# A change to a kernel

A Trainium2 kernel in Tile. Each change is traced through the code before it is run; then its result is given, and at the end why.

## The inputs

From the reference program:

~~~python
D_MODEL = 1024
BATCH = 1
SEQ = 4096
DEPTH = 1
DEC_BATCH = 1
DEC_SEQ = 32
PAST_LEN = 1024
CHUNK = 64
Q_BLOCK = 128
MIX_WIDTH = D_MODEL
ATTN_WIDTH = MIX_WIDTH // 2
POOL_WIDTH = MIX_WIDTH - ATTN_WIDTH
N_HEADS = 4
HEAD_DIM = ATTN_WIDTH // (2 * N_HEADS)
ROT_DIM = HEAD_DIM // 4
ROPE_THETA = 500000.0
POOL_WINDOWS = (2, 4, 8, 16)
N_POOL_GROUPS = len(POOL_WINDOWS)
POOL_GC = POOL_WIDTH // N_POOL_GROUPS
POOL_HIST = max(POOL_WINDOWS) - 1
IN_WIDTH = 4 * ATTN_WIDTH + 2 * POOL_WIDTH
NORM_EPS = 1e-6
SUBLN_EPS = 1e-5
NEG_INF = -1e30
kernel_name = "hybrid_diffattn_pool_stream_step"
_drawn_inputs = setup_inputs
def setup_inputs(seed: int = 0) -> dict:
    key = jax.random.key(seed)
    ks = jax.random.split(key, 18)
    nrm = jax.random.normal
    f32 = jnp.float32
    return {
        "x_prompt": nrm(ks[0], (BATCH, SEQ, D_MODEL), f32),
        "x_sample": nrm(ks[1], (DEC_BATCH, DEC_SEQ, D_MODEL), f32),
        "cache_k": nrm(ks[2], (DEPTH, DEC_BATCH, PAST_LEN, N_HEADS, 2 * HEAD_DIM), f32),
        "cache_v": nrm(ks[3], (DEPTH, DEC_BATCH, PAST_LEN, N_HEADS, 2 * HEAD_DIM), f32),
        "state_pool": nrm(ks[4], (DEPTH, DEC_BATCH, POOL_HIST, POOL_WIDTH), f32),
        "norm_g": 1.0 + 0.05 * nrm(ks[5], (DEPTH, D_MODEL), f32),
        "w_in": nrm(ks[6], (DEPTH, D_MODEL, IN_WIDTH), f32) * D_MODEL ** -0.5,
        "lambda_q1": 0.1 * nrm(ks[7], (DEPTH, HEAD_DIM), f32),
        "lambda_k1": 0.1 * nrm(ks[8], (DEPTH, HEAD_DIM), f32),
        "lambda_q2": 0.1 * nrm(ks[9], (DEPTH, HEAD_DIM), f32),
        "lambda_k2": 0.1 * nrm(ks[10], (DEPTH, HEAD_DIM), f32),
        "subln_g": 1.0 + 0.05 * nrm(ks[11], (DEPTH, 2 * HEAD_DIM), f32),
        "w_pool": nrm(ks[12], (DEPTH, N_POOL_GROUPS, POOL_GC, POOL_GC), f32) * POOL_GC ** -0.5,
        "pool_scale": 1.0 + 0.05 * nrm(ks[13], (DEPTH, POOL_WIDTH), f32),
        "w_out": nrm(ks[14], (DEPTH, MIX_WIDTH, D_MODEL), f32) * MIX_WIDTH ** -0.5,
        "final_g": 1.0 + 0.05 * nrm(ks[15], (D_MODEL,), f32),
    }
def setup_inputs(seed=0):
    import zlib
    import numpy as np
    out = dict(_drawn_inputs(seed))
    spreads = {}
    factors = {'lambda_q1': 26.296,
     'lambda_k1': 40.864,
     'lambda_q2': 32.935,
     'lambda_k2': 50.616,
     'subln_g': 3.386,
     'pool_scale': 3.444}
    for name, (base, spread) in spreads.items():
        noise = np.random.default_rng([zlib.crc32(name.encode()), seed]).standard_normal(out[name].shape)
        drawn = base * np.exp(spread * noise) if base else spread * noise
        out[name] = __import__('jax').numpy.asarray(drawn.astype(out[name].dtype))
    for name, factor in factors.items():
        out[name] = (out[name] * factor).astype(out[name].dtype)
    return out
~~~

## The kernel

This version passes the check below. Parts that the changes do not touch are left out, as marked.

~~~python
import math
from contextlib import ExitStack
import numpy as np
import concourse.bacc as bacc
import concourse.bass as bass
import concourse.tile as tile
from concourse import mybir
from concourse.bass_utils import run_bass_kernel_spmd
F32 = mybir.dt.float32
F32R = mybir.dt.float32r
BF16 = mybir.dt.bfloat16
AF = mybir.ActivationFunctionType
# ... lines 13 to 15 left out
DRAM = bass.MemoryType.DRAM
P = 128
D = 1024
NK = D // P
SEQ = 4096
DEC = 32
PAST = 1024
TOK = SEQ + DEC
NB = SEQ // P
# ... lines 25 to 30 stand in the diff
NEG = -1e30
SAMPLE_AT = 40
LAG = 6
FILL = 1.25
UNIT = 2
LAST = [7, 6, 31, 30, 5, 4, 29, 28, 3, 2, 27, 26, 1, 0, 25, 24, 23, 22, 8, 9, 21, 20, 19, 18, 17, 16, 15, 14, 13, 12, 11, 10]
FIRST = [7, 6, 5, 4, 15, 14, 13, 12, 31, 30, 0, 1, 29, 28, 2, 3, 27, 26, 25, 24, 23, 22, 8, 9, 21, 20, 10, 11, 19, 18, 17, 16]
FILL0 = 1.6
# ... lines 39 to 46 stand in the diff
def attention_chunks(nk):
    full, rem = divmod(nk, 1024)
    out = []
    if rem:
        pad, pieces = 0, [max(rem, 256)]
        if rem == 640:
            pad, pieces = 128, [384, 256]
        elif rem > 512:
            pieces = [512, rem - 512]
        out.append((full * 1024, rem, pad, pieces))
    for g in range(full):
        out.append((g * 1024, 1024, 0, [512, 512]))
    return out
def encoder(tc, a, o):
    nc = tc.nc
    V, S, G, T = nc.vector, nc.scalar, nc.gpsimd, nc.tensor
    dma = nc.sync.dma_start
    rdma = nc.gpsimd.dma_start
    with ExitStack() as es:
        def pool(name, bufs, **kw):
            return es.enter_context(tc.tile_pool(name=name, bufs=bufs, reuse_waits="tile", **kw))
        const = pool("const", 1)
        big = pool("big", 1)
        mid = pool("mid", 16)
        st = pool("st", 4)
# ... lines 72 to 78 stand in the diff
        gp_scr = dram.tile([2, 4, P, TOK], F32R, name="gp_scr")
        x_scr = dram.tile([TOK, D], F32, name="x_scr")
        w_scr = dram.tile([2, P, 8, D], F32R, name="w_scr")
        o_scr = dram.tile([TOK, NH * P], F32, name="o_scr")
        def m_tile(shape, dt=F32, name="m"):
            return mid.tile(shape, dt, tag="m", name=name)
        def b_tile(i, shape, name="b"):
            return big.tile(shape, F32R, tag=f"big{i}", name=name)
        def s_tile(shape, dt=F32, name="s"):
            return sm.tile(shape, dt, tag="s", name=name)
        def t_tile(shape, name):
            return tiny.tile(shape, F32, name=name)
        def split(hi, lo, src):
            S.copy(hi, src)
            V.tensor_sub(lo, src, hi)
        def mm3(ps, lh, ll, rh, rl, first, last):
            T.matmul(ps, lh, rh, start=first, stop=False)
            T.matmul(ps, lh, rl, start=False, stop=False)
            T.matmul(ps, ll, rh, start=False, stop=last)
        one = pool("one", 1, space=PSUM)
        two = pool("two", 3, space=PSUM)
        def p2_tile(name):
# ... lines 101 to 107 stand in the diff
            width = sum(c1 - c0 for c0, c1 in cols)
            w = []
            for k in range(NK):
                if k % 2 == 0:
# ... lines 112 to 118 stand in the diff
                    x += c1 - c0
                hi, lo = w[k][0][:, :width], w[k][1][:, :width]
                S.activation(hi, stg[:, :width], AF.Copy, scale=scale[:, k:k + 1])
                V.scalar_tensor_tensor(lo, stg[:, :width], scale[:, k:k + 1], hi.bitcast(F32),
                                       op0=ALU.mult, op1=ALU.subtract)
            return w
        gcol = const.tile([P, NK], F32, name="gcol")
        dma(gcol, a["gcol"])
        ident = const.tile([P, P], F32, name="ident")
        early = ExitStack()
# ... lines 129 to 137 stand in the diff
        def square(out, src, m, x, h):
            S.activation(out[:m], src, AF.Square, scale=SHRINK, accum_out=sqs[:m, x, h:h + 1])
        lamv = const.tile([P, 1], F32, name="lamv")
        shift = const.tile([P, 1], F32, name="shift")
        def lam_in():
            lv = s_tile([P, 4, 64], name="lv")
            dma(lv, a["lam"])
            lpr = s_tile([P, 2, 64], name="lpr")
            V.tensor_mul(lpr, lv[:, 0::2, :], lv[:, 1::2, :])
            lsum = t_tile([P, 2], "lsum")
            V.tensor_reduce(lsum, lpr, axis=AX.X, op=ALU.add)
            lexp = t_tile([P, 2], "lexp")
            S.activation(lexp, lsum, AF.Exp)
            V.tensor_sub(lamv, lexp[:, 1:2], lexp[:, 0:1])
            V.tensor_scalar_add(lamv, lamv, -LAM_INIT)
# ... lines 153 to 281 stand in the diff
            wph = econst.tile([P, 4, P], F32R, name="wph")
            wpl = econst.tile([P, 4, P], F32R, name="wpl")
            wps = s_tile([P, 4, P], name="wps")
            dma(wps, a["w_pool"].rearrange("g c d -> c g d"))
            split(wph, wpl, wps)
            icnt = econst.tile([P, 4, 16], F32, name="icnt")
            dma(icnt, a["icnt"])
            hist = econst.tile([P, 4, 16], F32, name="hist")
            G.memset(hist, 0.0)
# ... lines 291 to 318 stand in the diff
                w = ws[wi]
                for k in range(NK):
                    mm3(ps[:, :n], w[k][0][:, i * P:(i + 1) * P], w[k][1][:, i * P:(i + 1) * P],
                        xh[k][:, :n], xl[k][:, :n], k == 0, k == NK - 1)
                return ps
            def gate(sp, ps):
                t0, n, bc, xh, xl = sp
                z = s_tile([P, 512], name="z")
                V.tensor_mul(z[:, :n], ps[:, :n], bc[:, :n])
                t = s_tile([P, 512], name="t")
                S.activation(t[:, :n], z[:, :n], AF.Tanh, scale=0.5)
                V.scalar_tensor_tensor(z[:, :n], t[:, :n], 1.0, z[:, :n], op0=ALU.add, op1=ALU.mult)
                return z
            def windows(sp, ps, i):
                t0, n, bc, xh, xl = sp
                npr = min(n, SEQ - t0)
                h_ = s_tile([P, 512], F32R, name="mh")
                l_ = s_tile([P, 512], F32R, name="ml")
                segs = [(0, npr, hist)] + ([(npr, n, shist)] if n > npr else [])
                for c0, c1, pre in segs:
                    w = c1 - c0
                    u = s_tile([P, 528], name="u")
                    V.tensor_copy(u[:, 0:16], pre[:, i])
                    V.tensor_mul(u[:, 16:16 + w], ps[:, c0:c1], bc[:, c0:c1])
                    if pre is hist:
                        V.tensor_copy(hist[:, i], u[:, w:w + 16])
                    if t0 + n == TOK:
                        lt = etiny.tile([P, 16], F32, name="lt")
                        V.tensor_copy(lt, u[:, w:w + 16])
                        ends.append(("pool_prompt" if pre is hist else "pool_sample", i, lt))
                    cur = u
                    for s in range(i + 1):
                        sh, lo = 1 << s, (2 << s) - 1
                        nx = s_tile([P, 528], name="win")
                        V.tensor_add(nx[:, lo:16 + w], cur[:, lo:16 + w], cur[:, lo - sh:16 + w - sh])
                        cur = nx
                    V.scalar_tensor_tensor(u[:, 16:16 + w], cur[:, 16:16 + w], 1.0 / WINDOWS[i], u[:, 16:16 + w],
                                           op0=ALU.mult, op1=ALU.subtract) if t0 else first_mean(cur, u, w, i)
# ... lines 357 to 362 left out
            def pool_out(sp, i, mean, g):
                t0, n, bc, xh, xl = sp
                h_, l_ = mean
                ps = p1_tile("tp", "mps")
                mm3(ps[:, :n], wph[:, i], wpl[:, i], h_[:, :n], l_[:, :n], True, True)
                V.tensor_mul(g[:, :n], ps[:, :n], g[:, :n])
                hi = s_tile([P, 512], F32R, name="ph")
                lo = s_tile([P, 512], F32R, name="pl")
# ... lines 371 to 375 left out
                while ends:
                    key, i, lt = ends.pop(0)
                    lps = p1_tile("av", "lps")
# ... lines 379 to 386 left out
            nxt = span_in(*spans[0])
            ws = yield
            def channel(sp, x):
                kind, wi, i = order[x]
                ps = channels(ws, sp, wi, i)
# ... lines 392 to 408 left out
            def out_weights(k, n):
                r = slice(n * 512, (n + 1) * 512)
                stg, hi, lo = s_tile([P, 512], name="wst"), s_tile([P, 512], F32R, name="wh"), s_tile([P, 512], F32R, name="wl")
# ... lines 412 to 416 left out
            for si in range(len(spans) - 2):
                sp = nxt
                for x in range(12):
# ... lines 420 to 422 left out
                    if x == 3:
                        nxt = span_in(*spans[si + 1])
            sps = [nxt, span_in(*spans[-1])]
# ... lines 426 to 428 left out
            def last():
# ... lines 430 to 435 left out
        def attention_phase(first, filler, weights_in):
            class Row:
# ... lines 438 to 446 left out
                def soft(self, j, g, sc, w):
                    nm, last, ref = self.nm, g == self.ng - 1, self.ref[:, j:j + 1]
# ... lines 449 to 463 left out
                def stats(self):
# ... lines 465 to 476 left out
                    else:
                        V.reciprocal(self.inv, l[:, :, 0])
                        V.scalar_tensor_tensor(self.c, l[:, 0], self.inv[:, 1:2], lamv, op0=ALU.mult, op1=ALU.mult)
                def rescale(self, g):
                    if g < self.ng - 1 and g not in self.scaled:
                        self.scaled.add(g)
                        p = self.p[0][g][:, :self.chunks[g][1]]
                        S.activation(p, p, AF.Copy, scale=self.d[:, 0, g:g + 1])
                def combine(self, g, w):
                    self.rescale(g)
                    p1, p2 = self.p[0][g], self.p[1][g]
                    V.scalar_tensor_tensor(p1[:, :w], p2[:, :w], self.c[:, g:g + 1], p1[:, :w],
                                           op0=ALU.mult, op1=ALU.add)
            def transposed(blocks):
                tp = p1_tile("tp", "tp").rearrange("p (i t) -> p i t", i=4)
                for i, blk in enumerate(blocks):
                    T.transpose(tp[:blk.shape[1], i], blk, ident)
                at = s_tile([P, 4, P], name="at")
                n, r = len(blocks), blocks[0].shape[1]
                S.copy(at[:r, :n], tp[:r, :n])
                return at
            kv = {}
            slots, spare = {}, [7]
            def load_keys(h, g, after=None):
                if h == 0:
                    slots[h, g] = (0, 4, 5, 6)[g]
                else:
                    slots[h, g] = spare.pop(0)
                t = b_tile(slots[h, g], [P, 3, 1024], "kv")
                if after is not None:
                    pace(t[0:1, :, 0:1], after[0:1, 0:1].unsqueeze(1).to_broadcast([1, 3, 1]))
                for l in range(2):
                    rdma(t[l * 64:(l + 1) * 64, 0:2], k_scr[h, l, :, :, g * 1024:(g + 1) * 1024].rearrange("j d t -> d j t"))
                dma(t[:, 2].rearrange("p (b e) -> p b e", e=P).bitcast(F32), v_scr[h, :, g * 8:(g + 1) * 8])
                kv[h, g] = t
            qts = {}
            def load_q(h, qb):
                qb -= qb % 2
                if (h, qb // 2) in qts:
# ... lines 516 to 523 stand in the diff
                    super().__init__(attention_chunks((qb + 1) * P), None)
                    self.h, self.qb = h, qb
                    self.masked = 0 if (qb + 1) % 8 else self.ng - 1
                    self.av, self.blk = None, 0
                def tiles(self):
                    return [(j, g) for g in range(self.ng) for j in range(2)]
                def tile(self, j, g):
                    k0, w, pad, pieces = self.chunks[g]
                    qt = qts[self.h, self.qb // 2]
                    q0 = (self.qb % 2) * P
                    sc = p2_tile("sc")
                    off = pad
                    keys = kv[self.h, k0 // 1024][:, j]
                    kk = k0 % 1024
                    for pw in pieces:
                        for x in range(2):
                            T.matmul(sc[:, off:off + pw], qt[:, x, j, q0:q0 + P], keys[:, kk:kk + pw],
                                     start=x == 0, stop=x == 1)
                        off += pw
                        kk += pw
                    if k0 + w == (self.qb + 1) * P and g == self.masked:
                        V.memset(sc[0:64, pad + w - 64:pad + w], NEG)
                    self.soft(j, g, sc[:, pad:pad + w], w)
                def value(self, kb):
                    return kv[self.h, kb // 8][:, 2, kb % 8 * P:kb % 8 * P + P].bitcast(F32)
                def groups(self):
                    out = []
                    for g in [self.ng - 1] + list(range(self.ng - 1)):
# ... lines 552 to 554 left out
                def transpose(self, g, x, n):
                    if x == 0:
                        self.combine(g, self.chunks[g][1])
                    self.at = transposed([self.p[0][g][:, (x + i) * P:(x + i + 1) * P] for i in range(n)])
                def apply(self, g, x, n):
                    if self.av is None:
                        self.av = p1_tile("av", "av")
                    for i in range(n):
                        kb = self.chunks[g][0] // P + x + i
                        T.matmul(self.av[:, 0:P], self.at[:, i], self.value(kb), start=self.blk == 0,
                                 stop=self.blk == self.qb)
                        self.blk += 1
                    if self.blk > self.qb:
                        ot = tiny.tile([P, P], F32, name="ot", bufs=3)
                        V.tensor_scalar(ot, self.av[:, 0:P], self.inv[:, 0:1], CLIP, op0=ALU.mult, op1=ALU.min)
                        V.tensor_scalar_max(ot, ot, -CLIP)
                        dma(o_scr[self.qb * P:(self.qb + 1) * P, self.h * P:(self.h + 1) * P], ot)
                        squares.append([3, ot, LAST.index(self.qb), self.h])
            class SampleRow(Row):
                def __init__(self):
                    super().__init__([(0, PAST, 0, None), (PAST, DEC, 0, None)], None)
                    self.av, self.h, self.qb = None, -1, -1
                    self.ks = []
                    self.qz = [m_tile([P, NH, 2, P], F32R, name="qz") for _ in range(2)]
                    self.kn = s_tile([P, NH, 2, DEC], F32R, name="kn")
                    qs = s_tile([P, NH, 2, 2, DEC], name="qs")
                    ksm = s_tile([P, NH, 2, DEC], name="ksm")
# ... lines 582 to 589 stand in the diff
                        V.memset(self.qz[j].bitcast(F32), 0.0)
                        for h in range(NH):
                            V.tensor_copy(self.qz[j][:, h, :, h * DEC:(h + 1) * DEC], qs[:, h, :, j])
                def keys(self, i):
                    j, h = divmod(i, NH)
                    kc = m_tile([P, PAST], name="kc")
                    for half in range(2):
                        dma(kc[half * 64:(half + 1) * 64, :], a["ckT"][h, j * 64:(j + 1) * 64, :])
                    ks = m_tile([P, PAST], F32R, name="ks")
                    S.copy(ks, kc)
                    V.tensor_sub(ks[64:128], kc[64:128], ks[64:128])
                    self.ks.append(ks)
                def tile(self, j, g):
                    sc = p2_tile("sc")
                    for h in range(NH):
                        if g == 0:
                            ks = self.ks.pop(0)
                            cuts = [(0, 512), (512, 1024)]
                        else:
                            ks = self.kn[:, h, j]
                            cuts = [(0, DEC)]
                        for x in range(2):
                            for c0, c1 in cuts:
                                T.matmul(sc[:, c0:c1], self.qz[j][:, h, x], ks[:, c0:c1],
                                         start=h == 0 and x == 0, stop=h == 3 and x == 1)
                    w = self.chunks[g][1]
                    self.soft(j, g, sc[:, :w], w)
                def groups(self):
                    return [(0, 0, 4), (0, 4, 4), (1, 0, 1)]
                def transpose(self, g, x, n):
                    if x == 0:
                        self.combine(g, self.chunks[g][1])
                    w = P if g == 0 else DEC
                    self.at = transposed([self.p[0][g][:, (x + i) * P:(x + i) * P + w] for i in range(n)])
                def apply(self, g, x, n):
                    if self.av is None:
                        self.av = p1_tile("av", "av")
                    for i in range(n):
                        vc = s_tile([P, 512], name="vc")
                        if g == 0:
                            dma(vc, a["cv"][(x + i) * P:(x + i + 1) * P, :])
                            T.matmul(self.av, self.at[:, i], vc, start=x + i == 0, stop=False)
                        else:
                            dma(vc[:DEC].rearrange("t (h e) -> t h e", h=NH),
# ... lines 634 to 644 left out
            def step(tile=None):
                for s in squares:
                    s[0] -= 1
                while squares and (squares[0][0] < 0 or not (waiting or flight)):
                    _, ot, x, h = squares.pop(0)
                    square(sink, ot, P, x, h)
                due = waiting and (tile is None or waiting[0][0] <= clock[0])
                if due:
                    _, row, grp = waiting.pop(0)
# ... lines 654 to 680 left out
            loads = [(h, g) for h in range(1, NH) for g in range(4)]
# ... lines 682 to 735 left out
        def out_weights(half, slots, tiles, after=None):
# ... lines 737 to 748 left out
        class PoolPart:
# ... lines 750 to 762 left out
            def load(self):
                b = self.seq.pop(0)
                t0, m = b * P, (P if b < NB else DEC)
                hl = st.tile([P, 2, 4, P], F32R, tag="st", name="hl")
                rdma(hl[:, :, :, :m].rearrange("p l c t -> p (l c) t"),
                     gp_scr[:, :, :, t0:t0 + m].rearrange("l c p t -> p (l c) t"))
                xn = self.xw.tile([P, D], F32, tag="x", name="xn")
                dma(xn[:m], a["xn"][t0:t0 + m, :])
                return t0, m, hl, xn
            def unit(self):
                t0, m, hl, xn = self.blocks[0]
# ... lines 774 to 787 left out
        def output_phase():
# ... lines 789 to 793 left out
            def heads_in(x):
                b = seq[x]
                t0, m = b * P, (P if b < NB else DEC)
                both = m_tile([P, 2, 4, P], name="og")
# ... lines 798 to 801 left out
            def norms(x0, x1, m=P):
                sq, rr = sqs[:m, x0:x1], fgs[1][:m, x0:x1]
                V.tensor_scalar(rr, sq, 2.0 ** 100, P * 1e-5 * SHRINK ** 2, op0=ALU.min, op1=ALU.add)
                V.reciprocal(rr, rr)
                S.activation(rr, rr, AF.Sqrt, scale=P * SHRINK ** 2)
                V.scalar_tensor_tensor(rr, sq, 2.0 ** 128 * SHRINK ** 2, rr, op0=ALU.is_lt, op1=ALU.mult)
# ... lines 808 to 815 left out
            def mixed(x, t0, m, on, gt):
                op = p1_tile("tp", "op").rearrange("p (h t) -> p h t", h=NH)
# ... lines 818 to 820 left out
                hl = st.tile([P, 2, 4, P], F32R, tag="st", name="hl")
                S.copy(hl[:, 0, :, :m], gt[:, :, :m])
                xn = m_tile([P, D], name="xn")
# ... lines 824 to 827 left out
            def half(blk, yp, n, ysq):
                x, t0, m, hl, gt, xn = blk
# ... lines 830 to 841 left out
            def finish(blk, yr):
                x, t0, m, hl, gt, xn = blk
# ... lines 844 to 847 left out
            def run():
# ... lines 849 to 856 left out
                while part.left:
                    part.unit()
                    if part.left in (1, 3):
                        blks.append(mixed(*ahead.pop(0)))
                        low(*blks[-1])
                for x in range(NB + 1):
                    if x + 4 < NB + 1:
                        ahead.append(heads_in(x + 4))
                    if x == 20:
                        norms(NB - 4, NB)
                    blk = blks.pop(0)
                    m, hl = blk[2:4]
                    yp = p2_tile("yp")
                    yp = [yp[:, :512], p2_tile("yp")[:, :512] if x == NB else yp[:, 512:]]
# ... lines 871 to 873 left out
                    half(blk, yp, 0, ysq)
                    if done:
                        finish(*done)
                    if ahead:
                        blks.append(mixed(*ahead.pop(0)))
# ... lines 879 to 883 left out
                    half(blk, yp, 1, ysq)
# ... lines 885 to 889 left out
        attention_phase(last_channels, part, weights_in)
        run_output()
def layout(i):
    f = lambda x: np.ascontiguousarray(np.asarray(x), dtype=np.float32)
    xn = np.concatenate([f(i["x_prompt"])[0], f(i["x_sample"])[0]], axis=0)
    pos = np.concatenate([np.arange(SEQ), PAST + np.arange(DEC)]).astype(np.float32)
    inv = (np.float32(500000.0) ** (-np.arange(0, 16, 2, dtype=np.float32) / np.float32(16))).astype(np.float32)
    ang = (pos[:, None] * inv[None, :]).astype(np.float32)
# ... lines 898 to 903 stand in the diff
        "xT": xn.T,
        "ckT": f(i["cache_k"])[0, 0].transpose(1, 2, 0),
# ... lines 906 to 918 stand in the diff
    }
OUTS = {
    "y_prompt": ((SEQ, D), (1, SEQ, D)),
    "y_sample": ((DEC, D), (1, DEC, D)),
    "k_prompt": ((SEQ, 512), (1, 1, SEQ, NH, P)),
    "v_prompt": ((SEQ, 512), (1, 1, SEQ, NH, P)),
    "pool_prompt": ((HIST, 512), (1, 1, HIST, 512)),
    "k_sample": ((DEC, 512), (1, 1, DEC, NH, P)),
    "v_sample": ((DEC, 512), (1, 1, DEC, NH, P)),
    "pool_sample": ((HIST, 512), (1, 1, HIST, 512)),
}
def kernel(**inputs):
    nc = bacc.Bacc("TRN2", target_bir_lowering=False, num_devices=1)
    arrays = {k: np.ascontiguousarray(v, dtype=np.float32) for k, v in layout(inputs).items()}
    a = {k: nc.dram_tensor(k, v.shape, F32, kind="ExternalInput").ap() for k, v in arrays.items()}
    o = {k: nc.dram_tensor(k, s[0], F32, kind="ExternalOutput").ap() for k, s in OUTS.items()}
# ... lines 935 to 937 left out
    return tuple(r.results[0][k].reshape(s[1]) for k, s in OUTS.items())
~~~

## The check

Each version is built for the chip and then run in the instruction-level simulator with its race detector on. The run must end, and the outputs must be finite and agree with the reference within bounds. A version can fail by a data race, a semaphore race, a deadlock, NaN or inf, wrong values, a read of memory that it has not written, or a refusal by the build. The simulator fills memory that was never written with NaN and refuses most reads of bytes that still belong to an earlier tile. Tile gives a tile its slot at its first write; tiles of one tag take their slots in the order in which the code first writes them, while other ready work may be reordered; a deadlock over slots is found when the kernel is built.

## Change 1, to the kernel above

~~~diff
--- before.py
+++ after.py
@@ -25,6 +25,7 @@
 NH = 4
 HIST = 15
 LAM_INIT = 0.2
+SPANS = [(i * 512, 512) for i in range(7)] + [(3584, 256), (3840, 288)]
 WINDOWS = (2, 4, 8, 16)
 SHRINK = 2.0 ** -20
 CLIP = 2.0 ** 64
@@ -39,8 +40,6 @@
 FV = 1.5
 KG = (1,3,5)
 PACE = [2,4,6]
-AFTER = {1: 12, 2: 15}
-CSA = 7
 N0 = 8
 KEEP = 10
 ORDER = [7, 6, 5, 4, 31, 30, 0, 1, 29, 28, 2, 3, 27, 26, 25, 24, 23, 22, 8, 9, 21, 20, 10, 11, 19, 18, 17, 16, 15, 14, 13, 12]
@@ -72,7 +71,8 @@
         sm = pool("sm", 8)
         tiny = pool("tiny", 5)
         dram = pool("dram", 1, space=DRAM)
-        q_scr = dram.tile([NH, 2, 2, 64, TOK], F32R, name="q_scr")
+        q_scr = dram.tile([2, NH * 2, 64, TOK], F32R, name="q_scr")
+        rx_scr = dram.tile([1, TOK], F32, name="rx_scr")
         k_scr = dram.tile([NH, 2, 2, 64, TOK], F32R, name="k_scr")
         v_scr = dram.tile([NH, P, NB + 1, P], F32, name="v_scr")
         g_scr = dram.tile([4, P, TOK], F32, name="g_scr")
@@ -101,7 +101,7 @@
             return two.tile([P, 1024], F32, tag="two", name=name)
         def p1_tile(tag, name):
             return one.tile([P, 512], F32, tag=tag, name=name)
-        latest, stages = [None], []
+        latest = [None]
         def pace(t, after):
             G.tensor_copy(t, after)
         def load_w(src, cols, scale, slot):
@@ -112,7 +112,6 @@
                     t = b_tile(slot + k // 2, [P, 2, 2, 768], "w")
                 w.append((t[:, k % 2, 0], t[:, k % 2, 1]))
                 stg = m_tile([P, 768], name="wst")
-                stages.append(stg)
                 x = 0
                 for c0, c1 in cols:
                     dma(stg[:, x:x + c1 - c0], src[k * P:(k + 1) * P, c0:c1])
@@ -129,9 +128,7 @@
         econst = early.enter_context(tc.tile_pool(name="econst", bufs=1, reuse_waits="tile"))
         etiny = early.enter_context(tc.tile_pool(name="etiny", bufs=2, reuse_waits="tile"))
         cs = econst.tile([P, NB + 1, 2, 8], F32, name="cs")
-        ones = const.tile([P, P], F32, name="ones")
         rx = const.tile([P, NB + 1], F32, name="rx")
-        rxq = const.tile([P, NB + 1], F32, name="rxq")
         ss = const.tile([P, NB + 1], F32, name="ss")
         sqs = const.tile([P, NB + 1, NH], F32, name="sqs")
         sink = const.tile([P, P], BF16, name="sink")
@@ -153,129 +150,204 @@
             labs = t_tile([P, 1], "labs")
             V.tensor_reduce(labs, lamv, axis=AX.X, op=ALU.max, apply_absolute_value=True)
             V.tensor_scalar(shift, labs, 2.0 ** 60, -60.0 * math.log(2.0), op0=ALU.is_gt, op1=ALU.mult)
+        def x_tiles(n):
+            xh, xl, loads = [], [], []
+            per = 1024 // n
+            for k0 in range(0, NK, per):
+                kn = min(per, NK - k0)
+                xt, h_, l_ = [p.tile([P, 1024], d, tag=g, name="x")[:, :kn * n].rearrange("p (k t) -> p k t", k=kn)
+                              for p, d, g in ((st, F32, "st"), (mid, F32R, "m"), (mid, F32R, "m"))]
+                loads.append((k0, kn, xt, h_, l_))
+                xh += [h_[:, k] for k in range(kn)]
+                xl += [l_[:, k] for k in range(kn)]
+            return xh, xl, loads
+        def x_load(t0, n, k0, kn, xt, h_, l_):
+            dma(xt, a["xT"][k0 * P:(k0 + kn) * P, t0:t0 + n].rearrange("(k p) t -> p k t", p=P))
+            split(h_, l_, xt)
+        def x_in(t0, n):
+            xh, xl, loads = x_tiles(n)
+            for load in loads:
+                x_load(t0, n, *load)
+            return xh, xl
+        def scales(t0, n):
+            bc = s_tile([P, 512], name="bc")
+            dma(bc[:, :n], rx_scr[0:1, t0:t0 + n].to_broadcast([P, n]))
+            return bc
         def token_phase():
-            pieces = [(0, 0, 512, 0, 0), (0, 512, 768, 1, 0), (1, 0, 256, 1, 256), (1, 256, 768, 2, 0)]
-            def block_in(b):
-                t0, m = b * P, (P if b < NB else DEC)
-                xt = st.tile([P, NK, P], F32, tag="st", name="xt")
-                if b in AFTER:
-                    pace(xt[0:1, 0, 0:1], stages[AFTER[b]][0:1, 0:1])
-                dma(xt[:, :, :m], a["xT"][:, t0:t0 + m].rearrange("(k p) t -> p k t", p=P))
-                src = xt[:, :, :m]
-                xh = m_tile([P, NK, P], F32R, name="xh")
-                xl = m_tile([P, NK, P], F32R, name="xl")
-                split(xh[:, :, :m], xl[:, :, :m], src)
-                return [b, t0, m, xh, xl, None, [None] * 3]
-            def norms(blk):
-                b, t0, m = blk[:3]
-                xn = m_tile([P, D], name="xn")
+            w = [[None] * NK for _ in range(3)]
+            slots = {}
+            def load_piece(kind, k):
+                e = kind * NK + k
+                if e // 3 not in slots:
+                    slots[e // 3] = b_tile(e // 3, [P, 3, 2, 512], "w")
+                hi, lo = slots[e // 3][:, e % 3, 0], slots[e // 3][:, e % 3, 1]
+                w[kind][k] = (hi, lo)
+                stg = m_tile([P, 512], name="wst")
+                dma(stg, a["w_in"][k * P:(k + 1) * P, kind * 512:(kind + 1) * 512])
+                S.activation(hi, stg, AF.Copy, scale=gcol[:, k:k + 1])
+                V.scalar_tensor_tensor(lo, stg, gcol[:, k:k + 1], hi.bitcast(F32), op0=ALU.mult, op1=ALU.subtract)
+            def blocks(sp):
+                t0, n = sp[:2]
+                return [(t, min(P, t0 + n - t)) for t in range(t0, t0 + n, P)]
+            def norm(t0, m):
+                b = t0 // P
+                xn = st.tile([P, D], F32, tag="st", name="xn")
                 dma(xn[:m], a["xn"][t0:t0 + m, :])
                 junk = s_tile([P, D], BF16, name="junk")
                 S.activation(junk[:m], xn[:m], AF.Square, accum_out=ss[:m, b:b + 1])
                 V.tensor_scalar(ss[:m, b:b + 1], ss[:m, b:b + 1], 1.0 / D, 1e-6, op0=ALU.mult, op1=ALU.add)
                 V.reciprocal(ss[:m, b:b + 1], ss[:m, b:b + 1])
                 S.activation(rx[:m, b:b + 1], ss[:m, b:b + 1], AF.Sqrt)
-                V.tensor_scalar_mul(rxq[:m, b:b + 1], rx[:m, b:b + 1], 0.125)
-                blk[5] = m_tile([P, D], name="qk")
-            def accumulate(blk, ws, i, k):
-                b, t0, m, xh, xl, qk, banks = blk
-                wi, c0, c1, kind, x = pieces[i]
-                if banks[kind] is None:
-                    banks[kind] = p2_tile("ps")[:, 0:512]
-                mm3(banks[kind][:m, x:x + c1 - c0], xh[:, k, :m], xl[:, k, :m], ws[wi][k][0][:, c0:c1],
-                    ws[wi][k][1][:, c0:c1], k == 0, k == NK - 1)
-            def project(blk, ws, i):
-                for k in range(NK):
-                    accumulate(blk, ws, i, k)
-            def evacuate(blk, kind):
-                b, t0, m, xh, xl, qk, banks = blk
-                ps = banks[kind]
-                if kind == 0:
-                    V.tensor_scalar_mul(qk[:m, 0:512], ps[:m], rxq[:m, b:b + 1])
-                elif kind == 1:
-                    S.activation(qk[:m, 512:1024], ps[:m], AF.Copy, scale=rx[:m, b:b + 1])
-                else:
-                    v = s_tile([P, 512], name="v")
-                    S.activation(v[:m], ps[:m], AF.Copy, scale=rx[:m, b:b + 1])
-                    dma(o["v_prompt"][t0:t0 + m, :] if b < NB else o["v_sample"], v[:m])
-                    dma(v_scr[:, :m, b].rearrange("h t e -> t h e"), v[:m].rearrange("t (h e) -> t h e", h=NH))
-            def rotate(blk):
-                b, t0, m, xh, xl, qk, banks = blk
-                ab = qk[:m].rearrange("t (g d) -> t g d", d=64)[:, :, 0:16].rearrange("t g (z f) -> t g z f", z=2)
-                rc = s_tile([P, 16, 2, 8], name="rc")
-                rs = s_tile([P, 16, 2, 8], name="rs")
-                bc = lambda i: cs[:m, b, i].unsqueeze(1).unsqueeze(1).to_broadcast([m, 16, 2, 8])
-                G.tensor_mul(rc[:m], ab, bc(0))
-                G.tensor_mul(rs[:m], ab, bc(1))
-                G.tensor_sub(ab[:, :, 0], rc[:m, :, 0], rs[:m, :, 1])
-                G.tensor_add(ab[:, :, 1], rc[:m, :, 1], rs[:m, :, 0])
-                dma(o["k_prompt"][t0:t0 + m, :] if b < NB else o["k_sample"], qk[:m, 512:1024])
-            def transposes(blk):
-                b, t0, m, xh, xl, qk, banks = blk
-                for i, scr in ((0, q_scr), (1, k_scr)):
-                    tp = p1_tile("tp" if i == 0 else "av", "tp").rearrange("p (h t) -> p h t", h=NH)
-                    for h in range(NH):
-                        T.transpose(tp[:, h, :m], qk[:m, i * 512 + h * P:i * 512 + (h + 1) * P], ident[:m, :m])
-                    hi = s_tile([P, NH, P], F32R, name="hi")
-                    lo = s_tile([P, NH, P], F32R, name="lo")
-                    split(hi[:, :, :m], lo[:, :, :m], tp[:, :, :m])
-                    for l, t in ((0, hi), (1, lo)):
-                        dma(scr[:, l, :, :, t0:t0 + m].rearrange("h j d t -> (j d) h t").bitcast(F32),
-                            t[:, :, :m].bitcast(F32))
-            blk = block_in(0)
-            ws = [load_w(a["w_in"], [(0, 768)], gcol, 0)]
-            norms(blk)
-            for t in (cs[0:1, 0, 0, 0:1], ident[0:1, 0:1]):
-                pace(t, stages[CSA][0:1, 0:1])
+                dma(rx_scr[0:1, t0:t0 + m].rearrange("o t -> t o"), rx[:m, b:b + 1])
+            def table(t0, n):
+                tab = st.tile([P, 2, 512], F32, tag="st", name="tab")
+                dma(tab[:, :, :n], a["rope"][:, :, t0:t0 + n])
+                return tab
+            def q_sum(ps, sp, i, k):
+                n, xh, xl = sp[1:4]
+                c = slice(i * P, (i + 1) * P)
+                mm3(ps[:, :n], w[0][k][0][:, c], w[0][k][1][:, c], xh[k][:, :n], xl[k][:, :n], k == 0, k == NK - 1)
+            def q_out(ps, sp, i, bc, tab):
+                t0, n = sp[:2]
+                z = s_tile([P, 512], name="z")
+                V.scalar_tensor_tensor(z[:, :n], ps[:, :n], 0.125, bc[:, :n], op0=ALU.mult, op1=ALU.mult)
+                if i == 0:
+                    zs = s_tile([P, 512], name="zs")
+                    S.copy(zs[0:64, :n], z[64:128, :n])
+                    S.copy(zs[64:128, :n], z[0:64, :n])
+                    V.tensor_mul(z[:, :n], z[:, :n], tab[:, 0, :n])
+                    V.tensor_mul(zs[:, :n], zs[:, :n], tab[:, 1, :n])
+                    V.tensor_add(z[:, :n], z[:, :n], zs[:, :n])
+                hi = s_tile([P, 512], F32R, name="hi")
+                lo = s_tile([P, 512], F32R, name="lo")
+                split(hi[:, :n], lo[:, :n], z[:, :n])
+                for l, t in ((0, hi), (1, lo)):
+                    for p0, p1, d in ((0, 64, 0), (64, 128, 8)) if i == 0 else ((0, P, i * 16),):
+                        dma(q_scr[l, :, d:d + (p1 - p0) // 8, t0:t0 + n].rearrange("g d t -> g d t").bitcast(F32),
+                            t[p0:p1, :n].bitcast(F32))
+            def project(ps, sp, t0, m, kind, k):
+                c = slice(t0 - sp[0], t0 - sp[0] + m)
+                xh, xl = sp[2:4]
+                mm3(ps[:m], xh[k][:, c], xl[k][:, c], w[kind][k][0], w[kind][k][1], k == 0, k == NK - 1)
+            def keys_out(ps, t0, m):
+                b = t0 // P
+                kt = s_tile([P, 512], name="kt")
+                S.activation(kt[:m], ps[:m], AF.Copy, scale=rx[:m, b:b + 1])
+                ab = kt[:m].rearrange("t (g d) -> t g d", d=64)[:, :, 0:16].rearrange("t g (z f) -> t g z f", z=2)
+                rot = s_tile([P, 2, 8, 2, 8], name="rot")
+                rc, rs = rot[:m, 0], rot[:m, 1]
+                bc = lambda i: cs[:m, b, i].unsqueeze(1).unsqueeze(1).to_broadcast([m, 8, 2, 8])
+                G.tensor_mul(rc, ab, bc(0))
+                G.tensor_mul(rs, ab, bc(1))
+                G.tensor_sub(ab[:, :, 0], rc[:, :, 0], rs[:, :, 1])
+                G.tensor_add(ab[:, :, 1], rc[:, :, 1], rs[:, :, 0])
+                dma(o["k_prompt"][t0:t0 + m, :] if b < NB else o["k_sample"], kt[:m])
+                return t0, m, kt
+            def keys_across(t0, m, kt):
+                tp = p1_tile("tp", "tp").rearrange("p (h t) -> p h t", h=NH)
+                for h in range(NH):
+                    T.transpose(tp[:, h, :m], kt[:m, h * P:(h + 1) * P], ident[:m, :m])
+                hi = s_tile([P, NH, P], F32R, name="hi")
+                lo = s_tile([P, NH, P], F32R, name="lo")
+                split(hi[:, :, :m], lo[:, :, :m], tp[:, :, :m])
+                for l, t in ((0, hi), (1, lo)):
+                    dma(k_scr[:, l, :, :, t0:t0 + m].rearrange("h j d t -> (j d) h t").bitcast(F32),
+                        t[:, :, :m].bitcast(F32))
+            def values_out(ps, t0, m):
+                b = t0 // P
+                v = s_tile([P, 512], name="v")
+                S.activation(v[:m], ps[:m], AF.Copy, scale=rx[:m, b:b + 1])
+                dma(o["v_prompt"][t0:t0 + m, :] if b < NB else o["v_sample"], v[:m])
+                dma(v_scr[:, :m, b].rearrange("h t e -> t h e"), v[:m].rearrange("t (h e) -> t h e", h=NH))
+            def bank():
+                return p2_tile("ps")[:, 0:512]
+            def span(t0, n):
+                return (t0, n) + x_in(t0, n)
+            t0, n = SPANS[0]
+            xh, xl, xl_loads = x_tiles(n)
+            sp = (t0, n, xh, xl)
+            pair = [p2_tile("ps") for _ in range(2)]
+            qb = [pair[i // 2][:, i % 2 * 512:i % 2 * 512 + 512] for i in range(4)]
+            for k in range(NK):
+                load_piece(0, k)
+                k0, kn, xt, h_, l_ = xl_loads[k // 2]
+                x_load(t0, n, k, 1, *[t[:, k % 2:k % 2 + 1] for t in (xt, h_, l_)])
+                for i in range(4):
+                    q_sum(qb[i], sp, i, k)
+            raw = []
+            for i in range(4):
+                raw.append(s_tile([P, 512], name="raw"))
+                S.copy(raw[i], qb[i])
+            for k in range(NK):
+                load_piece(1, k)
+            bl = blocks(sp)
+            for t in bl[:2]:
+                norm(*t)
             dma(cs, a["cossin"])
             dma(ident, a["ident"])
-            V.memset(ones, 1.0)
-            ws.append(load_w(a["w_in"], [(768, 1536)], gcol, 4))
+            for t in bl[2:]:
+                norm(*t)
+            both = p2_tile("ps")
+            kb = [both[:, 0:512], both[:, 512:1024]]
             for k in range(NK):
-                accumulate(blk, ws, 0, k)
-                accumulate(blk, ws, 1, k)
-            evacuate(blk, 0)
-            nxt = block_in(1)
+                for i in range(2):
+                    project(kb[i], sp, *bl[i], 1, k)
             for k in range(NK):
-                accumulate(blk, ws, 2, k)
-                accumulate(blk, ws, 3, k)
-            evacuate(blk, 1)
-            rotate(blk)
-            evacuate(blk, 2)
-            norms(nxt)
-            for b in range(1, NB - 1):
-                last, blk = blk, nxt
-                project(blk, ws, 0)
-                evacuate(blk, 0)
-                transposes(last)
-                nxt = block_in(b + 1)
-                project(blk, ws, 1)
-                project(blk, ws, 2)
-                evacuate(blk, 1)
-                rotate(blk)
-                norms(nxt)
-                project(blk, ws, 3)
-                evacuate(blk, 2)
+                load_piece(2, k)
+            keys = [keys_out(kb[i], *bl[i]) for i in range(2)]
+            for t in bl[2:]:
+                ps = bank()
+                for k in range(NK):
+                    project(ps, sp, *t, 1, k)
+                keys.append(keys_out(ps, *t))
+            bc, tab = scales(t0, n), table(t0, n)
+            for i in range(4):
+                q_out(raw[i], sp, i, bc, tab)
+            def v_part(sp, t, key):
+                ps = bank()
+                for k in range(NK):
+                    if k == 4 and key:
+                        keys_across(*key)
+                    project(ps, sp, *t, 2, k)
+                values_out(ps, *t)
+            def q_part(sp, bc, tab):
+                for i in range(4):
+                    ps = bank()
+                    for k in range(NK):
+                        q_sum(ps, sp, i, k)
+                    q_out(ps, sp, i, bc, tab)
+            def k_part(sp, t):
+                ps = bank()
+                for k in range(NK):
+                    project(ps, sp, *t, 1, k)
+                return keys_out(ps, *t)
+            nxt = span(*SPANS[1])
+            for i, t in enumerate(bl):
+                v_part(sp, t, keys[i])
+                norm(*blocks(nxt)[i])
+            for s in range(1, len(SPANS) - 2):
+                sp = nxt
+                bl = blocks(sp)
+                q_part(sp, scales(*sp[:2]), table(*sp[:2]))
+                nxt = span(*SPANS[s + 1])
+                nbl = blocks(nxt)
+                keys = [k_part(sp, t) for t in bl]
+                for i, t in enumerate(bl):
+                    v_part(sp, t, keys[i])
+                    if i < len(nbl):
+                        norm(*nbl[i])
             lam_in()
-            tail = [nxt]
-            tail.append(block_in(NB))
-            norms(tail[-1])
-            for i, t in enumerate(tail):
-                project(t, ws, 0)
-                evacuate(t, 0)
-                if i == 0:
-                    transposes(blk)
-                project(t, ws, 1)
+            sps = [nxt, span(*SPANS[-1])]
+            for t in blocks(sps[1]):
+                norm(*t)
+            for sp in sps:
+                q_part(sp, scales(*sp[:2]), table(*sp[:2]))
+            todo = [(sp, t) for sp in sps for t in blocks(sp)]
+            keys = [k_part(sp, t) for sp, t in todo]
             ws2 = [load_w(a["w_in"], [(1536, 2048), (2048, 2176), (2560, 2688)], gcol, 0)]
             next(channel)
-            for t in tail:
-                project(t, ws, 2)
-                evacuate(t, 1)
-                rotate(t)
-                project(t, ws, 3)
-                evacuate(t, 2)
-            for t in tail:
-                transposes(t)
+            for (sp, t), key in zip(todo, keys):
+                v_part(sp, t, key)
             ws2.append(load_w(a["w_in"], [(2176, 2560), (2688, 3072)], gcol, 4))
             return ws2
         def channel_phase():
@@ -291,28 +363,10 @@
             shist = econst.tile([P, 4, 16], F32, name="shist")
             G.memset(shist, 0.0)
             dma(shist[:, :, 1:16], a["spT"].rearrange("(g p) t -> p g t", p=P))
-            spans = [(i * 512, 512) for i in range(7)] + [(3584, 256), (3840, 288)]
+            spans = SPANS
             def span_in(t0, n):
-                bc = s_tile([P, 512], name="bc")
-                bps = p1_tile("av", "bps")
-                for i in range((n + P - 1) // P):
-                    m = min(P, n - i * P)
-                    b = t0 // P + i
-                    dg = etiny.tile([P, P], F32, name="dg")
-                    V.tensor_scalar_mul(dg[:m, :m], ident[:m, :m], rx[:m, b:b + 1])
-                    T.matmul(bps[:, i * P:i * P + m], ones[:m, :], dg[:m, :m], start=True, stop=True)
-                S.copy(bc[:, :n], bps[:, :n])
-                xh, xl = [], []
-                per = 1024 // n
-                for k0 in range(0, NK, per):
-                    kn = min(per, NK - k0)
-                    xt, h_, l_ = [p.tile([P, 1024], d, tag=g, name="x")[:, :kn * n].rearrange("p (k t) -> p k t", k=kn)
-                                  for p, d, g in ((st, F32, "st"), (mid, F32R, "m"), (mid, F32R, "m"))]
-                    dma(xt, a["xT"][k0 * P:(k0 + kn) * P, t0:t0 + n].rearrange("(k p) t -> p k t", p=P))
-                    split(h_, l_, xt)
-                    xh += [h_[:, k] for k in range(kn)]
-                    xl += [l_[:, k] for k in range(kn)]
-                return t0, n, bc, xh, xl
+                bc = scales(t0, n)
+                return (t0, n, bc) + x_in(t0, n)
             def channels(ws, sp, wi, i):
                 t0, n, bc, xh, xl = sp
                 ps = p2_tile("ps")
@@ -516,8 +570,8 @@
                     return
                 qt = st.tile([P, 2, 2, 256], F32R, tag="st", name="qt")
                 for half in range(2):
-                    rdma(qt[half * 64:(half + 1) * 64].rearrange("d l j t -> d (l j) t"),
-                         q_scr[h, :, :, :, qb * P:qb * P + 256].rearrange("l j d t -> d (l j) t"))
+                    rdma(qt[half * 64:(half + 1) * 64],
+                         q_scr[:, 2 * h:2 * h + 2, :, qb * P:qb * P + 256].rearrange("l j d t -> d l j t"))
                 qts[h, qb // 2] = qt
             class PromptRow(Row):
                 def __init__(self, h, qb):
@@ -582,8 +636,7 @@
                     for half in range(2):
                         r = slice(half * 64, (half + 1) * 64)
                         for h in range(NH):
-                            dma(qs[r, h].rearrange("d l j t -> d (l j) t"),
-                                q_scr[h, :, :, :, SEQ:TOK].rearrange("l j d t -> d (l j) t").bitcast(F32))
+                            dma(qs[r, h], q_scr[:, 2 * h:2 * h + 2, :, SEQ:TOK].rearrange("l j d t -> d l j t").bitcast(F32))
                             dma(ksm[r, h], k_scr[h, half, :, :, SEQ:TOK].rearrange("j d t -> d j t").bitcast(F32))
                     V.tensor_copy(self.kn, ksm)
                     for j in range(2):
@@ -898,6 +951,13 @@
     cossin = np.zeros(((NB + 1) * P, 2, 8), np.float32)
     cossin[:TOK, 0] = np.cos(ang)
     cossin[:TOK, 1] = np.sin(ang)
+    col = np.arange(512).reshape(8, 64)
+    perm = np.concatenate([col[:, 0:8].ravel(), col[:, 8:16].ravel()] + [col[:, d:d + 16].ravel() for d in (16, 32, 48)])
+    w_in = f(i["w_in"])[0]
+    rope = np.zeros((2, 8, 2, 8, TOK), np.float32)
+    rope[:, :, 0] = np.cos(ang).T
+    rope[0, :, 1] = -np.sin(ang).T
+    rope[1, :, 1] = np.sin(ang).T
     cnt = np.minimum(np.arange(16)[None, :] + 1, np.array(WINDOWS)[:, None])
     return {
         "xn": xn,
@@ -906,13 +966,14 @@
         "cv": f(i["cache_v"]).reshape(PAST, NH * P),
         "spT": f(i["state_pool"])[0, 0].T,
         "gcol": f(i["norm_g"])[0].reshape(NK, P).T,
-        "w_in": f(i["w_in"])[0],
+        "w_in": np.concatenate([w_in[:, perm], w_in[:, 512:]], axis=1),
         "lam": np.broadcast_to(np.stack([f(i[k])[0] for k in ("lambda_q1", "lambda_k1", "lambda_q2", "lambda_k2")])
                                [None], (P, 4, 64)),
         "outcol": np.concatenate([f(i["subln_g"]).reshape(1, P), f(i["pool_scale"]).reshape(4, P)], axis=0).T,
         "w_pool": f(i["w_pool"])[0],
         "w_out": f(i["w_out"])[0],
         "final_g": np.broadcast_to(f(i["final_g"])[None], (P, D)),
+        "rope": rope.transpose(0, 1, 3, 2, 4).reshape(P, 2, TOK),
         "cossin": cossin.reshape(NB + 1, P, 2, 8).transpose(1, 0, 2, 3),
         "icnt": np.broadcast_to((1.0 / cnt)[None], (P, 4, 16)),
         "ident": np.eye(P),
~~~

### Trace

1. The diff, hunk by hunk.
- `SPANS` becomes global (nine spans). `AFTER` and `CSA` go.
- `q_scr` is now `[2, 8, 64, TOK]`. `rx_scr` `[1, TOK]` is new in DRAM.
- `stages` goes, along with the `pace` calls that used it. `ones` and `rxq` go from `const`.
- New `x_tiles`, `x_load`, `x_in` (tags `st`, `m`) and `scales` (tag `s`).
- `token_phase` is rewritten: weights in `big0..7`, q sums in two `two` tiles, `raw`, `kt`, `rot`, `z`, `zs`, `hi`, `lo`, `v` and `junk` under tag `s`, `tab` and `xn` under `st`, `tp` in `one`.
- `span_in` reads its scales from `rx_scr`.
- `qt` and `qs` loads use the new `q_scr` layout, as four-dimensional patterns.
- `layout` adds `perm` and `rope` and permutes the first 512 columns of `w_in`.

2. Does the permutation match the rotation? `perm` has 64 + 64 + 3·128 = 512 entries. Column chunk 0 puts dims 0..7 of eight groups on partitions 0..63 and dims 8..15 on 64..127. `rope.transpose(0, 1, 3, 2, 4)` puts partition at z·64 + g·8 + d, the same order. The low half gets x1·cos − x2·sin and the high half x2·cos + x1·sin, as `rotate` did. The stores use `d:d + (p1 - p0) // 8`: 0..8, 8..16, then 16..32, 32..48 and 48..64. All 64 rows are covered, so the values agree.

3. Do the weight slots line up? Piece e = kind·8 + k lies in `big{e // 3}`, and e runs 0..23, so the slots are 0..7. Each holds 3·2·512 = 3072 elements, against 2·2·768 = 3072 in `load_w`. The `load_w` at slot 0 replaces e = 0..11, which are kind 0 and kind 1 with k < 4. Every `k_part` is traced before it. Kind 2 starts at e = 16 in slot 5 and stays until the second `load_w`. This is sound.

4. Who writes `rx_scr` before `scales` reads it? For span 0, all four `norm` calls precede `scales(t0, n)`. For span 1, `norm(*blocks(nxt)[i])` runs inside the four `v_part` trips. For s = 6, `nbl` has two blocks and both are normed. The last span has blocks at 3840, 3968 and 4096 (m = 32), normed before `q_part`. Every column is written, and Tile tracks the DRAM tile.

5. Are the new operands legal? `zs[0:64]` from `z[64:128]` is a ScalarE copy between partition starts 64 and 0. `z` times `tab` starts both SBUF inputs at partition 0. `V.scalar_tensor_tensor` has one PSUM input at most. The q store pairs an `[8, 8, n]` DRAM pattern with a `[64, n]` SBUF one, and the `qt` load has four dims whose (l, j) pair cannot merge, because the strides are 8·64·TOK and 64·TOK with j counting 2. The Trainium skill does not say whether the builder accepts either. If the builder split the partition dim of the SBUF side, its DMA page warns that a later dim stepping partitions mis-addresses. These stay open as possible faults.

6. Tag `m`, 16 slots: span 0 holds 8 (h and l, four each), and span 1 takes 8 more while `v_part` needs none. At the end the tail spans hold 4 + 6 = 10, and `next(channel)` wants 8 more. The last two wait for `v_part` of the tail, which asks for no `m` tile, so other ready work frees them.

7. Tag `s` has `sm = pool("sm", 8)`, so 8 slots. The order of first writes in the first span is:
- `raw[0..3]` by `S.copy(raw[i], qb[i])`;
- four `junk` tiles, each released after its Square;
- `kt0`, `rot0`, `kt1`, `rot1`, then `kt2`, `rot2`, `kt3`, `rot3`;
- `bc` in `scales`;
- `z` for i = 0, then `zs`, `hi`, `lo`, and so on;
- only then the `hi`, `lo` of `keys_across` and the `v` of `values_out`.

Who releases `raw[i]`? Only `V.scalar_tensor_tensor(z[:, :n], ps[:, :n], 0.125, bc[:, :n], ...)` in `q_out`. Who releases `kt`? Its last reader is `T.transpose(tp[:, h, :m], kt[:m, ...])` in `keys_across`.

8. The occupancy by hand:
- after `raw`: 4;
- after `kt0`, `kt1`, `kt2` with their `rot` tiles released: 7;
- `kt3`: 8;
- `rot3`: a ninth tile is needed.

Can something free a slot here? The V projection of block 0 and the transposes of `kt0` need weights, a `two` tile, `ident` and the `tp` bank, and none of these needs an `s` slot. The scheduler may run them ahead, so `kt0` can go. `rot3` then gets its slot and releases it after the two GpSimd combines.

9. The next tile is `bc`, in the slot `rot3` left. Live now: `raw0..3`, `kt1`, `kt2`, `kt3`, `bc` = 8. The next is `z` for i = 0, a ninth. Is there another release?
- `raw[0]` is read by the instruction that writes `z`, which itself waits for the slot.
- `bc` is read by all four `q_out` calls, so it stays.
- `kt1` needs a second `tp` tile. `one = pool("one", 1, space=PSUM)` gives that tag one slot, held by the `tp` of `kt0`.
- That `tp` is released by `split(hi[:, :, :m], lo[:, :, :m], tp[:, :, :m])`, whose `hi` is an `s` tile first written after `z` in code order.

The ring closes: `z` waits for `kt1` or `raw0`, `kt1` for `tp`, `tp` for `hi`, `hi` for its turn behind `z`. If the scheduler does not pull the transposes of `kt0` ahead, it stops one tile sooner, at `rot3`.

10. Could the count be softened? All of these are `s_tile` with `tag="s"`, so their sizes do not matter. Span 0 has `blocks(sp)` = 4 entries, and `keys` receives two from the first comprehension and two from the loop over `bl[2:]`, all before `scales`. The count of four `kt` and four `raw` is fixed. Later spans have no `raw`, and their four `kt` coexist with one `rot`, which fits. The first span alone is at fault.

11. The remaining place: `span_in` in the channel phase drops the `ones` matmul and reads `scales`. Neither `ones` nor `rxq` is used in any printed line afterwards. The permuted w_in changes only columns 0..511, and the channel loads start at 1536.

12. Weighing: the slot ring in the first span holds on every schedule, since first writes under a tag keep code order. The DMA shapes of step 5 could bring a refusal while the code is traced, ahead of scheduling, but no printed line establishes that. The forecast is a deadlock over the eight `s` slots, found when the kernel is built.

Verdict before the run: it deadlocks (chance of passing: 5 in 100).

### Result

The version deadlocked.

~~~text
DeadlockException: Deadlock detected!
Tile d_9833 (needed by I-9836, InstMemset from kernel.py::500) is waiting for a slot of tag 'd' (without tag= or offset=, a tile's tag is its name) of pool 'tiny' (bufs=5); all of that tag's slots are held by d_9189, d_9307, d_9395, d_9519, d_9628.
Tile xn_769 (needed by I-770, InstDMACopy from kernel.py::195) is waiting for a slot of tag 'st' of pool 'st' (bufs=4); all of that tag's slots are held by tab_519, xn_625, xn_673, xn_721.
Tile z_521 (needed by I-522, InstTensorScalarPtr from kernel.py::213) is waiting for a slot of tag 's' of pool 'sm' (bufs=8); all of that tag's slots are held by bc_517, kt_443, kt_476, kt_509, raw_275, raw_277, raw_279, raw_281.
Tile tp_646 (needed by I-647, InstMatmult from kernel.py::249) is waiting for a slot of tag 'tp' (without tag= or offset=, a tile's tag is its name) of pool 'one' (bufs=1); all of that tag's slots are held by tp_598.
Tile ps_729 (needed by I-730, InstMatmult from kernel.py::95) is waiting for a slot of tag 'two' of pool 'two' (bufs=3); all of that tag's slots are held by ps_585, ps_633, ps_681.
If the tiles on a line above must be live at the same time, raise bufs= for their tag or give some of them another tag.
  line 996, in kernel: with tile.TileContext(nc) as tc:
~~~

## Trying a fix

Steps 7 to 9 found this ring. The message shows it: `z_521` waits on tag `s` of `sm`, whose 8 slots hold four `raw`, four-less-one `kt` and `bc_517`, while `tp_646` waits behind `tp_598`. Moving `raw` to the 16 slots of `m` empties four places.

~~~diff
--- before.py
+++ after.py
@@ -277,5 +277,5 @@
             raw = []
             for i in range(4):
-                raw.append(s_tile([P, 512], name="raw"))
+                raw.append(m_tile([P, 512], name="raw"))
                 S.copy(raw[i], qb[i])
             for k in range(NK):
~~~

Taken in code order, the first span now peaks at 8 `s` slots: four `kt`, `bc`, `z`, `hi` and `lo`, with `zs` already dead. Tag `m` holds 8 operand tiles, four `raw` and one staging tile, 13 of 16, and `raw` ends before span 1 takes 8 more. The tail reaches five `kt`, `bc`, `hi` and `lo`, again 8. Its 18 wanted `m` tiles are relieved by `v_part`. Unproven DMA patterns in `q_out` remain the main risk. Chance of passing: 77 in 100.

The patched version was refused by the build.

~~~text
ValueError: Unable to balance aps with more than 3 dims for APs qt_8760 and q_scr_75 with shapes [64, 4, 1, 256] and [64, 2, 2, 256]; aps [[1024, 64], [256, 4], [1, 1], [1, 256]] and [[4128, 64], [2113536, 2], [264192, 2], [1, 256]]
  Generated at kernel.py:573
  line 996, in kernel: with tile.TileContext(nc) as tc:
~~~

### A second try, on top of the first

The slot ring of the first try is gone; the refusal it hid now shows. The message sets `qt_8760`, with aps `[1024, 64], [256, 4], [1, 1], [1, 256]`, against `q_scr_75`, with strides 2113536 for l and 264192 for j. Now j steps 64·4128 = 264192 and l steps 8 times that, so two j steps do not make one l step, and both stay beside d and t: four dims, where three is the limit. The change's layout `[2, NH * 2, 64, TOK]` set this off; before, (l j) merged. The `qs` load has the same shape. One DMA per l leaves d, j, t. The `q_out` store is changed too: if the builder split its SBUF side into g and d, that would step partitions in a later SBUF dim, which the Trainium skill's "DMA: Bandwidth & Descriptors" says mis-addresses. One DMA per g keeps partitions in dim 0.

~~~diff
--- before.py
+++ after.py
@@ -224,6 +224,8 @@
                 for l, t in ((0, hi), (1, lo)):
                     for p0, p1, d in ((0, 64, 0), (64, 128, 8)) if i == 0 else ((0, P, i * 16),):
-                        dma(q_scr[l, :, d:d + (p1 - p0) // 8, t0:t0 + n].rearrange("g d t -> g d t").bitcast(F32),
-                            t[p0:p1, :n].bitcast(F32))
+                        r = (p1 - p0) // 8
+                        for g in range(8):
+                            dma(q_scr[l, g, d:d + r, t0:t0 + n].bitcast(F32),
+                                t[p0 + g * r:p0 + (g + 1) * r, :n].bitcast(F32))
             def project(ps, sp, t0, m, kind, k):
                 c = slice(t0 - sp[0], t0 - sp[0] + m)
@@ -571,6 +573,7 @@
                 qt = st.tile([P, 2, 2, 256], F32R, tag="st", name="qt")
                 for half in range(2):
-                    rdma(qt[half * 64:(half + 1) * 64],
-                         q_scr[:, 2 * h:2 * h + 2, :, qb * P:qb * P + 256].rearrange("l j d t -> d l j t"))
+                    for l in range(2):
+                        rdma(qt[half * 64:(half + 1) * 64, l],
+                             q_scr[l, 2 * h:2 * h + 2, :, qb * P:qb * P + 256].rearrange("j d t -> d j t"))
                 qts[h, qb // 2] = qt
             class PromptRow(Row):
@@ -637,5 +640,7 @@
                         r = slice(half * 64, (half + 1) * 64)
                         for h in range(NH):
-                            dma(qs[r, h], q_scr[:, 2 * h:2 * h + 2, :, SEQ:TOK].rearrange("l j d t -> d l j t").bitcast(F32))
+                            for l in range(2):
+                                dma(qs[r, h, l],
+                                    q_scr[l, 2 * h:2 * h + 2, :, SEQ:TOK].rearrange("j d t -> d j t").bitcast(F32))
                             dma(ksm[r, h], k_scr[h, half, :, :, SEQ:TOK].rearrange("j d t -> d j t").bitcast(F32))
                     V.tensor_copy(self.kn, ksm)
~~~

Each q load now has three dims, d, j and t, and each q store has two, with its rows on adjacent partitions. The eight stores per range cover d of 8 or 16 rows for every g, so all 64 rows are written and the values are unchanged. The slot counts stay as in the first try. The new risk is only the larger number of DMAs that Tile must track; a value fault in the rewritten phase could still be hidden behind the refusal. Chance of passing: 85 in 100.

The patched version passed the check.

The run confirms that the slot ring and the refusal at the `qt` load are both gone; nothing was run on a chip. The patch cures both faults and keeps the design. It gives up the larger transfers: each q store becomes eight DMAs and each q load two. The first try is false in naming "DMA patterns in `q_out`" as the main risk: the refusal came at the `qt` load. No run had refused that store and none tested its hunk alone. The second try's "would step partitions" is therefore an inference about how the builder splits the pattern, and the need for that hunk is not proven.

## Why change 1 failed

Slots: tiles of one tag get their slots in code order of first write, as given with the check, so while a tile waits with all slots held, a release that needs a later tile of the same tag cannot come. Here `z` waited, and every release of a held tile needed `z` or a tile behind it. Before the change, `qk` lay in `m`, outside tag `s`, and no `raw` existed.

DMA shapes: the second message gives the rule, that access patterns with more than three dims left cannot be balanced. The old layout `[NH, 2, 2, 64, TOK]` kept l and j adjacent, so they merged into one dim, and the old loads wrote `(l j)`.

On a chip. The build stops while the instructions are being ordered, so no program exists and nothing reaches a chip.

The trace in hindsight. Steps 7 to 9 decided it, and step 9 counts the holders that the message lists.

Step 10 is false for the tail in "their four `kt` coexist with one `rot`": there `todo` has 2 + 3 = 5 blocks, so five `kt` are live with one `rot`, six of eight, which still fits.

Step 9 is false in "it stops one tile sooner, at `rot3`": `bc` lies between, so that is two tiles sooner.

Step 5 rightly left the `qt` load open and saw that (l, j) cannot merge. Step 12 is false in placing such a refusal "ahead of scheduling": it appeared only once the slot ring was gone.

To carry over. When a rewritten phase stages several results in a shared rotating tag, count the tiles live at each first write in code order. Check whether every release needs a later tile of that same tag, including through a one-slot PSUM tag. When a DRAM layout changes, recount the dims that each DMA is left with after merging.
